# A change to a kernel

A Trainium2 kernel in Tile. Each change is traced through the code before it is run; then its result is given, and at the end why.

## The inputs

From the reference program:

~~~python
D_MODEL = 1024
BATCH = 1
SEQ = 1024
DEPTH = 1
DEC_BATCH = 1
DEC_SEQ = 64
PAST_LEN = 512
CHUNK = 64
Q_BLOCK = 128
EPS = 1e-6
MLA_HEADS = 4
Q_LORA = 384
KV_LORA = 256
QK_NOPE = 128
QK_ROPE = 64
QK_DIM = QK_NOPE + QK_ROPE
V_DIM = 128
ROPE_THETA = 10000.0
MLA_WIDTH = MLA_HEADS * V_DIM
GLA_HEADS = 4
GLA_DK = 64
GLA_DV = 128
GLA_GATE_RANK = 16
GLA_TAU = 16.0
GLA_WIDTH = GLA_HEADS * GLA_DV
MIX_WIDTH = MLA_WIDTH + GLA_WIDTH
IN_SPLITS = (Q_LORA, KV_LORA, QK_ROPE, GLA_HEADS * GLA_DK, GLA_HEADS * GLA_DK, GLA_WIDTH, GLA_GATE_RANK, GLA_WIDTH)
IN_COLS = Q_LORA + KV_LORA + QK_ROPE + 2 * GLA_HEADS * GLA_DK + GLA_WIDTH + GLA_GATE_RANK + GLA_WIDTH
D_FF = 4 * D_MODEL
kernel_name = 'hymba_mla_gla_adaln_stream_step'
_drawn_inputs = setup_inputs
def setup_inputs(seed: int = 0) -> dict:
    key = jax.random.key(seed)
    ks = jax.random.split(key, 28)
    def nrm(k, shape, s):
        return jax.random.normal(k, shape, jnp.float32) * s
    def gain(k, shape):
        return 1.0 + 0.02 * jax.random.normal(k, shape, jnp.float32)
    return {
        'x_prompt': nrm(ks[0], (BATCH, SEQ, D_MODEL), 1.0),
        'x_sample': nrm(ks[1], (DEC_BATCH, DEC_SEQ, D_MODEL), 1.0),
        'cache_mla_latent': nrm(ks[2], (DEPTH, DEC_BATCH, PAST_LEN, KV_LORA), 1.0),
        'cache_mla_krope': nrm(ks[3], (DEPTH, DEC_BATCH, PAST_LEN, QK_ROPE), 1.0),
        'state_gla': nrm(ks[4], (DEPTH, DEC_BATCH, GLA_HEADS, GLA_DK, GLA_DV), 1.0),
        'c_prompt': nrm(ks[5], (BATCH, D_MODEL), 1.0),
        'c_sample': nrm(ks[6], (DEC_BATCH, D_MODEL), 1.0),
        'w_ada': nrm(ks[7], (DEPTH, D_MODEL, 6 * D_MODEL), D_MODEL ** -0.5),
        'b_ada': nrm(ks[8], (DEPTH, 6 * D_MODEL), 0.02),
        'g_norm1': gain(ks[9], (DEPTH, D_MODEL)),
        'w_in': nrm(ks[10], (DEPTH, D_MODEL, IN_COLS), D_MODEL ** -0.5),
        'g_q_lora': gain(ks[11], (DEPTH, Q_LORA)),
        'w_uq': nrm(ks[12], (DEPTH, Q_LORA, MLA_HEADS * QK_DIM), Q_LORA ** -0.5),
        'g_kv_lora': gain(ks[13], (DEPTH, KV_LORA)),
        'w_ukv': nrm(ks[14], (DEPTH, KV_LORA, MLA_HEADS * (QK_NOPE + V_DIM)), KV_LORA ** -0.5),
        'g_q_head': gain(ks[15], (DEPTH, QK_DIM)),
        'g_k_head': gain(ks[16], (DEPTH, QK_DIM)),
        'w_gate_up': nrm(ks[17], (DEPTH, GLA_GATE_RANK, GLA_HEADS * GLA_DK), GLA_GATE_RANK ** -0.5),
        'b_gate_up': nrm(ks[18], (DEPTH, GLA_HEADS * GLA_DK), 0.1),
        'g_gla_out': gain(ks[19], (DEPTH, GLA_WIDTH)),
        'w_out': nrm(ks[20], (DEPTH, MIX_WIDTH, D_MODEL), MIX_WIDTH ** -0.5),
        'g_norm2': gain(ks[21], (DEPTH, D_MODEL)),
        'w_up': nrm(ks[22], (DEPTH, D_MODEL, D_FF), D_MODEL ** -0.5),
        'w_down': nrm(ks[23], (DEPTH, D_FF, D_MODEL), D_FF ** -0.5),
    }
def setup_inputs(seed=0):
    import zlib
    import numpy as np
    out = dict(_drawn_inputs(seed))
    spreads = {}
    factors = {'cache_mla_krope': 4.311,
     'g_norm1': 3.115,
     'g_q_lora': 24.199,
     'g_kv_lora': 7.148,
     'g_q_head': 25.071,
     'g_k_head': 23.158,
     'g_gla_out': 22.333,
     'g_norm2': 10.261}
    for name, (base, spread) in spreads.items():
        noise = np.random.default_rng([zlib.crc32(name.encode()), seed]).standard_normal(out[name].shape)
        drawn = base * np.exp(spread * noise) if base else spread * noise
        out[name] = __import__('jax').numpy.asarray(drawn.astype(out[name].dtype))
    for name, factor in factors.items():
        out[name] = (out[name] * factor).astype(out[name].dtype)
    return out
~~~

## The kernel

This version passes the check below. Parts that the changes do not touch are left out, as marked.

~~~python
from contextlib import ExitStack
import numpy as np
import concourse.bass as bass
import concourse.tile as tile
from concourse import mybir
from concourse.masks import make_identity
from concourse._compat import with_exitstack
F32 = mybir.dt.float32
F32R = mybir.dt.float32r
I32 = mybir.dt.int32
AF = mybir.ActivationFunctionType
ALU = mybir.AluOpType
AX = mybir.AxisListType
PSUM = bass.MemoryType.PSUM
DRAM = bass.MemoryType.DRAM
P = 128
D = 1024
KT = D // P
SEQ = 1024
DEC = 64
PAST = 512
TOK = SEQ + DEC
H = 4
# ... lines 24 to 26 left out
TILES = [(i * P, P) for i in range(8)] + [(SEQ, DEC)]
HT = TOK // 2
CHUNKS = [(0, 384), (384, 384), (768, 320)]
# ... lines 30 to 32 left out
class Stream:
    def __init__(self, gen):
        self.gen, self.ready, self.cond = gen, 0.0, None
def interleave(gens, rest=()):
    t = 0.0
    streams = [g if isinstance(g, Stream) else Stream(g) for g in gens]
    for s in streams:
        s.ready = 0.0
    while any(s not in rest for s in streams):
        able = [s for s in streams if s.cond is None or s.cond()]
        assert able, "streams wait for each other"
        ready = [s for s in able if s.ready <= t]
        if not ready:
            t = min(s.ready for s in able)
            continue
        s = ready[0]
        try:
            pe, wait, s.cond = next(s.gen)
            t += pe
            s.ready = t + wait
# ... lines 53 to 56 left out
def layer(ctx: ExitStack, tc: tile.TileContext, I, O):
    nc = tc.nc
    ACT, DVE, POOL, PE, SP = nc.scalar, nc.vector, nc.gpsimd, nc.tensor, nc.sync
# ... lines 60 to 66 left out
    def tp_bank():
        return psT.tile([P, 512], F32, name="tp")
    def g_bank():
        return psG.tile([P, 512], F32, name="g")
    def mm3(out, ah, al, bh, bl, first, last, more=False):
        PE.matmul(out, lhsT=ah, rhs=bh, start=first, stop=False, skip_group_check=more)
        PE.matmul(out, lhsT=ah, rhs=bl, start=False, stop=False, skip_group_check=more)
        PE.matmul(out, lhsT=al, rhs=bh, start=False, stop=last, skip_group_check=more)
    def heads(ap):
        return ap.rearrange("p (h t) -> p h t", h=H)
    def split(hi, lo, src, eng):
        ACT.copy(hi, src)
        eng.tensor_tensor(out=lo, in0=src, in1=f32(hi), op=ALU.subtract)
    def sub(out, a, b, eng):
        eng.tensor_tensor(out=out, in0=a, in1=b, op=ALU.subtract)
# ... lines 82 to 86 left out
    POOL.memset(mhalf, -0.5)
    scT = const.tile([P, KT, 32], F32, name="scT")
    POOL.memset(scT, 0.0)
    ones = const.tile([P, P], F32, name="ones")
    POOL.memset(ones, 1.0)
    def rstd(out, ss, n, w, inv, eps=EPS):
        POOL.tensor_scalar(out=out, in0=ss, scalar1=inv, scalar2=eps, op0=ALU.mult, op1=ALU.add)
        POOL.tensor_tensor(out=out, in0=out, in1=mhalf[:n, :w], op=ALU.pow)
    vT = const.tile([P, 91], F32, name="vT")
    pv = tp_bank()
    PE.transpose(pv[:, 0:91], vs, ident[:91, :91])
# ... lines 98 to 106 left out
    cq_d = dram.tile([P, 3, TOK], F32, name="cq_d")
    lat_d = dram.tile([P, 2, TOK], F32, name="lat_d")
    r_d = dram.tile([P, H, TOK], F32, name="r_d")
    mix_d = dram.tile([P, 8, TOK], F32, name="mix_d")
    u_d = dram.tile([7, 16, P, HT], F32, name="u_d")
    x2_d = dram.tile([P, 8, TOK], F32, name="x2_d")
    def mod_rows(m, k):
        return I["w_ada"][k * P:(k + 1) * P, m * D:(m + 1) * D]
    def mod_vec(m, wpool, tag, mpool, bank, ahead, was=None, after=3500):
        wait = 3500 if was is None else 1000
# ... lines 117 to 123 left out
        for k in range(KT):
            yield 0, wait, None
            wait = min(wait, after)
            if acc is None:
                acc = bank()
            for j in range(4):
                mm = PE.matmul(acc[32 * j:32 * j + 32, 0:256], lhsT=scT[:, k, :], rhs=was[k][:, 256 * j:256 * (j + 1)],
# ... lines 131 to 137 left out
        ACT.copy(ms, acc[:, 0:256])
        yield 0, 1000, None
        tp = tp_bank()
        for hf in range(2):
            PE.transpose(tp[:, hf * P:(hf + 1) * P], ms[:, hf * P:(hf + 1) * P], ident)
        src = tp[:, 0:256].rearrange("p (h j r) -> p j h r", h=2, r=32)[:, :, :, 0:2]
        bia = bT[:, 8 * m:8 * m + 8].rearrange("p (j h s) -> p j h s", h=2, s=1).broadcast_to([P, 4, 2, 2])
        DVE.tensor_tensor(out=modT[:, m].rearrange("p (j h) s -> p j h s", h=2), in0=src, in1=bia, op=ALU.add)
        if m in (1, 4):
            i, gT = (0, g1T) if m == 1 else (1, g2T)
            DVE.tensor_scalar(out=G12[:, i], in0=modT[:, m], scalar1=1.0, scalar2=None, op0=ALU.add)
            DVE.tensor_tensor(out=G12[:, i], in0=G12[:, i],
                              in1=gT.rearrange("p (k s) -> p k s", s=1).broadcast_to([P, KT, 2]), op=ALU.mult)
# ... lines 151 to 155 left out
    def load_group(key, src, nk, n, step=2, after=None, pool=None):
# ... lines 157 to 169 left out
        for u, (k, kn) in enumerate(units):
            ACT.copy(wh[:, k:k + kn], raws[u])
# ... lines 172 to 183 left out
    def attn_pool(name, bufs):
        return actx.enter_context(tc.tile_pool(reuse_waits="tile", name=name, bufs=bufs))
    gctx = ExitStack()
    gqkp = gctx.enter_context(tc.tile_pool(reuse_waits="tile", name="gqkp", bufs=1))
    ada = [hpool.tile([P, KT, D // 2], F32, name="ada", tag="hl"), gqkp.tile([P, KT, D // 2], F32, name="ada", tag="gqk")]
    h, gqk = {}, []
# ... lines 190 to 193 left out
    def loader():
        for j, (key, a, b) in enumerate(GROUPS):
# ... lines 196 to 199 left out
    def columns(key, m, c0, cn):
        wh, wl = groups[key]
        ms = slice(P * m, P * m + P)
        ps = mm_bank()
        for kt in range(KT):
            mm3(ps[:, :cn], wh[:, kt, ms], wl[:, kt, ms], h["h"][:, kt, c0:c0 + cn], h["l"][:, kt, c0:c0 + cn],
                kt == 0, kt == KT - 1)
            yield 480, 0, None
        return ps[:, :cn]
    def rows(key, off, n, w):
        wh, wl = groups[key]
        ps = mm_bank()
        for kt in range(KT):
            mm3(ps[:n, :w], h["h"][:, kt, off:off + n], h["l"][:, kt, off:off + n], wh[:, kt, :w], wl[:, kt, :w],
                kt == 0, kt == KT - 1)
            yield w * 1.25, 0, None
        return ps[:n, :w]
    with ExitStack() as sctx:
        xp = sctx.enter_context(tc.tile_pool(reuse_waits="tile", name="xp0", bufs=1))
        hf = xp.tile([P, KT, TOK], F32, name="hf")
        bcs = {}
        def load_x(c):
            c0, cn = CHUNKS[c]
            for k in (0, 4):
                SP.dma_start(hf[:, k:k + 4, c0:c0 + cn],
                             I["x_T"][k * P:(k + 4) * P, c0:c0 + cn].rearrange("(k p) n -> p k n", p=P))
# ... lines 226 to 237 left out
        LO = ((DVE, POOL), (POOL, POOL))
        def split_first(hf, j):
            for u in (2 * hf, 2 * hf + 1):
                wh, wl = groups[GROUPS[j][0]]
                hi, lo, raw = wh[:, 2 * u:2 * u + 2], wl[:, 2 * u:2 * u + 2], first.pop((j, u))
                mm = ACT.copy(hi, raw)
                m2 = LO[hf][j].tensor_tensor(out=lo, in0=raw, in1=f32(hi), op=ALU.subtract)
# ... lines 245 to 253 left out
        def scales(c):
            c0, cn = CHUNKS[c]
            sq = xp.tile([P, KT, 384], F32, name="sq")
            for k in (0, 4):
                mm = ACT.activation(sq[:, k:k + 4, :cn], hf[:, k:k + 4, c0:c0 + cn], AF.Square)
# ... lines 259 to 261 left out
            for n in (4, 2, 1):
                mm = (POOL if n == 4 and c == 2 else DVE).tensor_tensor(out=sq[:, 0:n, :cn], in0=sq[:, 0:n, :cn],
# ... lines 264 to 268 left out
            pm = tp_bank()
            for j, (o, n) in enumerate(blocks):
                mm = PE.matmul(pm[:n, j:j + 1], lhsT=sq[:, 0, o:o + n], rhs=ones[:, 0:1], start=True, stop=True)
# ... lines 272 to 277 left out
            for j0, j1, n in ((0, 3, P),) if c < 2 else ((0, 2, P), (2, 3, DEC)):
                pin(DVE.tensor_scalar(out=st[:n, j0:j1], in0=pm[:n, j0:j1], scalar1=1.0 / D, scalar2=EPS,
                                      op0=ALU.mult, op1=ALU.add))
                pin(POOL.tensor_tensor(out=st[:n, j0:j1], in0=st[:n, j0:j1], in1=mhalf[:n, 0:j1 - j0], op=ALU.pow))
            dg = xp.tile([P, 3, P], F32, name="dg")
            for j, (o, n) in enumerate(blocks):
                DVE.tensor_scalar(out=dg[:n, j, :n], in0=ident[:n, :n], scalar1=st[:n, j:j + 1], scalar2=None, op0=ALU.mult)
            yield 0, 1500 if c == 0 else 2000, None
            bcs[c] = g_bank()
            for j, (o, n) in enumerate(blocks):
                mm = PE.matmul(bcs[c][:, o:o + n], lhsT=ones[:n, :], rhs=dg[:n, j, :n], start=True, stop=True)
# ... lines 289 to 291 left out
        def spans(c):
            c0, cn = CHUNKS[c]
            return [(s, a, b) for s, (a, b) in enumerate(((c0, min(c0 + cn, SEQ)), (SEQ, c0 + cn))) if a < b]
        def parts(k, a, b):
            split(h["h"][:, k, a:b], h["l"][:, k, a:b], hf[:, k, a:b], DVE if k % 2 and b > 384 else DVE)
        def normed(c):
            c0, cn = CHUNKS[c]
            bc = bcs.pop(c)
            for k in range(KT):
                yield 600, 0, has(f"mod 1 {k // 4}")
                for s, a, b in spans(c):
                    x = hf[:, k, a:b]
                    DVE.scalar_tensor_tensor(out=x, in0=x, scalar=G12[:, 0, k, s:s + 1], in1=bc[:, a - c0:b - c0],
                                             op0=ALU.mult, op1=ALU.mult)
                parts(k, c0, c0 + cn)
# ... lines 307 to 310 left out
        def start():
# ... lines 312 to 318 left out
            acc = g_bank()
# ... lines 320 to 333 left out
            for n in "hl":
                h[n] = hpool.tile([P, KT, TOK + 2], F32R, name="h" + n)
# ... lines 336 to 340 left out
        def scale_rows(hf, acc, ks):
            for k in ks:
                for j in range(4):
                    mm = PE.matmul(acc[32 * j:32 * j + 32, 0:P], lhsT=scT[:, k, :], rhs=ada[hf][:, k, P * j:P * j + P],
                                   start=(k == 0), stop=(k == KT - 1), tile_position=(0, 32 * j))
                    if PINS[hf]:
                        tc.keep_in_program_order(mm)
        def scale_end(hf, acc):
            ms = dp.tile([P, 256], F32, name="lat", bufs=1)[:, 0:P]
            mm = ACT.copy(ms, acc[:, 0:P])
            if PINS[hf]:
                tc.keep_in_program_order(mm)
            tp = tp_bank()
            mm = PE.transpose(tp[:, 0:P], ms, ident)
            if PINS[hf]:
                tc.keep_in_program_order(mm)
            ks = slice(4 * hf, 4 * hf + 4)
            def wide(v):
                return v.rearrange("p (k s) -> p k s", s=1).broadcast_to([P, 4, 2])
            m1, G1 = modT[:, 1, ks], G12[:, 0, ks]
            DVE.tensor_tensor(out=m1, in0=tp[:, 0:P].rearrange("p (j r) -> p j r", r=32)[:, :, 0:2],
                              in1=wide(bT[:, 8 + 4 * hf:12 + 4 * hf]), op=ALU.add)
            DVE.tensor_scalar(out=G1, in0=m1, scalar1=1.0, scalar2=None, op0=ALU.add)
            DVE.tensor_tensor(out=G1, in0=G1, in1=wide(g1T[:, ks]), op=ALU.mult)
            done.add(f"mod 1 {hf}")
        PINS = (True, False)
        def scale():
            yield 0, 0, has("mod 1 0")
            acc = g_bank()
            for k in range(0, KT, 2):
                scale_rows(1, acc, (k, k + 1))
# ... lines 372 to 378 stand in the diff
            yield from mod_vec(0, rawp, "raw", dp, mm_bank, 3, after=1500)
            sh = modT[:, 0]
            split(h["h"][:, :, TOK:], h["l"][:, :, TOK:], sh, DVE)
            done.add("shift")
            for c in range(3):
                c0, cn = CHUNKS[c]
                yield 2000, 0, has(f"qk {c}")
                for k in range(KT):
                    for s, a, b in spans(c):
                        x, s1 = hf[:, k, a:b], sh[:, k, s:s + 1]
                        if k % 2:
                            DVE.tensor_scalar(out=x, in0=x, scalar1=s1, scalar2=None, op0=ALU.add)
                        else:
                            ACT.activation(h["h"][:, k, a:b], x, AF.Identity, bias=s1)
                            DVE.scalar_tensor_tensor(out=h["l"][:, k, a:b], in0=x, scalar=s1, in1=f32(h["h"][:, k, a:b]),
                                                     op0=ALU.add, op1=ALU.subtract)
# ... lines 395 to 400 stand in the diff
            for hf in range(2):
                for i, g, m, ps in banks:
                    yield 0, 0, has(f"half {hf} {g}", f"h 0 {hf}")
                    wh, wl = groups[f"A{g}"]
                    ms = slice(P * m, P * m + P)
                    for kt in range(4 * hf, 4 * hf + 4):
                        mm3(ps, wh[:, kt, ms], wl[:, kt, ms], h["h"][:, kt, c0:c0 + cn], h["l"][:, kt, c0:c0 + cn],
# ... lines 408 to 414 stand in the diff
                    yield 600, 1000, has(f"A{g}", f"h {c}", *(["shift"] if c == 2 else []))
# ... lines 416 to 430 stand in the diff
        weights = Stream(loader())
        interleave([start(), scale(), first_groups(), weights, shifts(), qk()], rest=(weights,))
    gqk = gqk[0]
    with gctx:
        big = gctx.enter_context(tc.tile_pool(reuse_waits="tile", name="big", bufs=1))
        gw = gctx.enter_context(tc.tile_pool(reuse_waits="tile", name="gw", bufs=2))
        sm = gctx.enter_context(tc.tile_pool(reuse_waits="tile", name="smg", bufs=2))
        gkv_bc = dp.tile([P, 256], F32, name="gkv_bc", bufs=1)
        SP.dma_start(gkv_bc, I["g_kv_lora"].broadcast_to([P, 256]))
        bcum = big.tile([P, 2, TOK], F32, name="bcum")
        wg = big.tile([33, 256], F32, name="wg")
        POOL.memset(wg, 0.0)
        ACT.dma_start(wg[0:16], I["w_gate_up"])
        SP.dma_start(wg[32:33], I["b_gate_up"])
        glrT = [big.tile([33, 384], F32, name=f"glrT{j}") for j in range(2)]
        for t in glrT:
            POOL.memset(t[0:32], 0.0)
            POOL.memset(t[32:33], 1.0)
        masks = big.tile([P, 7, 64], I32, name="masks")
# ... lines 450 to 459 stand in the diff
                SP.dma_start(SBk[2][64 * j:64 * j + 64, p, P * j:P * j + P], I["state_gla"][2 * p + j])
        gvs = {}
        def main():
            yield 0, 0, has("B0")
            for c in range(3):
                c0, cn = CHUNKS[c]
                tl = [(i, off, n) for i, (off, n) in enumerate(TILES) if c0 <= off < c0 + cn]
                for i, off, n in tl:
                    if i >= 4:
                        yield 1000, 0, has(f"gla {i - 4}")
                    ps = yield from rows("B0", off, n, 264)
                    gvs[i] = gw.tile([P, 512], F32, name="gv", bufs=4)
                    ACT.copy(gvs[i][:n, 0:264], ps)
                yield 1500, 0, has("B1")
                glr = glrT[c % 2]
                for part in (tl[:1], tl[1:]) if c == 0 else (tl,):
                    for i, off, n in part:
                        ps = yield from rows("B1", off, n, 264)
                        DVE.tensor_copy(gvs[i][:n, 264:512], ps[:, 0:248])
                        gl = sm.tile([P, 16], F32, name="gl")
                        DVE.tensor_copy(gl[:n], ps[:, 248:264])
                        tp = tp_bank()
                        PE.transpose(tp[0:16, 0:n], gl[:n], ident[:n, :n])
                        DVE.tensor_copy(glr[0:16, off - c0:off - c0 + n], tp[0:16, 0:n])
                    t0, tn = part[0][1], sum(n for _, _, n in part)
                    for p in range(2):
                        z = g_bank()
                        PE.matmul(z[:, :tn], lhsT=wg[:, p * P:(p + 1) * P], rhs=glr[:, t0 - c0:t0 - c0 + tn],
                                  start=True, stop=True)
                        a = gw.tile([P, 384], F32, name="sq")
                        ACT.activation(a[:, :tn], z[:, :tn], AF.Abs)
                        ACT.activation(a[:, :tn], a[:, :tn], AF.Exp, scale=-1.0)
                        ACT.activation(a[:, :tn], a[:, :tn], AF.Ln, bias=1.0)
                        DVE.scalar_tensor_tensor(out=a[:, :tn], in0=z[:, :tn], scalar=0.0, in1=a[:, :tn],
                                                 op0=ALU.min, op1=ALU.subtract)
                        for i, off, n in part:
                            DVE.tensor_tensor_scan(bcum[:, p, off:off + n], ones[:, :n], a[:, off - t0:off - t0 + n],
                                                   0.0, op0=ALU.mult, op1=ALU.add)
                    done.update(f"gates {i}" for i, _, _ in part)
            done.update(("end B0", "end B1"))
            for g in range(2):
                yield 2000, 0, has(f"C{g}")
                for m in range(2):
                    for (c0, cn) in CHUNKS:
                        ps = yield from columns(f"C{g}", m, c0, cn)
                        r = gw.tile([P, 384], F32, name="cq")
                        (ACT.copy if c0 else DVE.tensor_copy)(r[:, :cn], ps)
                        SP.dma_start(r_d[:, 2 * g + m, c0:c0 + cn], r[:, :cn])
                done.add(f"end C{g}")
        def latents():
            yield 2000, 0, has("D1")
            for i in (8, 0, 1, 2, 3, 4, 5, 6, 7):
                off, n = TILES[i]
                s = i == 8
                ps = yield from rows("D1", off, n, 320)
                cn_ = dp.tile([P, 256], F32, name="cn")
                s2 = dp.tile([P, 2], F32, name="s2")
                ACT.activation(cn_[:n], ps[:, 0:256], AF.Square, accum_out=s2[:n, 0:1])
                rstd(s2[:n, 1:2], s2[:n, 0:1], n, 1, 1.0 / 256)
                DVE.tensor_scalar(out=cn_[:n], in0=ps[:, 0:256], scalar1=s2[:n, 1:2], scalar2=None, op0=ALU.mult)
                ki = 12 if s else i
                ACT.copy(kraw[:n, ki], ps[:, 256:320])
                lat = dp.tile([P, 256], F32, name="lat", bufs=1)
                DVE.tensor_tensor(out=lat[:n], in0=cn_[:n], in1=gkv_bc[:n], op=ALU.mult)
                ol, ok = (O["lat_s"], O["kr_s"]) if s else (O["lat_p"], O["kr_p"])
                oo = 0 if s else off
                ACT.dma_start(ol[oo:oo + n], lat[:n])
                SP.dma_start(ok[oo:oo + n], kraw[:n, ki])
                tails.append((i, off, n, cn_))
                while len(tails) > (0 if i == 7 else 1):
                    j, o2, n2, c2 = tails.pop(0)
                    tp = tp_bank()
                    for b in range(2):
                        PE.transpose(tp[:, b * P:b * P + n2], c2[:n2, b * P:(b + 1) * P], ident[:n2, :n2])
                    cl = dp.tile([P, 2, P], F32, name="cl", bufs=1)
                    for b in range(2):
                        ACT.activation(cl[:, b, :n2], tp[:, b * P:b * P + n2], AF.Copy, scale=gkvT[:, b:b + 1])
                    SP.dma_start(lat_d[:, :, o2:o2 + n2], cl[:, :, :n2])
                    done.add(f"lat {j}")
                    yield 220, 1500, None
            done.add("end D1")
        tails = []
        def gla():
            rot = 0
# ... lines 544 to 575 stand in the diff
                ready = [prep(halves[0])]
                be = sm.tile([P, 2], F32, name="be")
                DVE.tensor_scalar(out=be, in0=b[:, :, n - 1], scalar1=1.0 / 16, scalar2=None, op0=ALU.mult)
                E1 = gw.tile([P, 2, P], F32, name="E1")
                ACT.activation(E1[:, :, :n], b, AF.Exp, scale=1.0 / 16)
                kk = gw.tile([P, 2, P], F32, name="kk")
                for p in range(2):
                    ACT.activation(kk[:, p, :n], b[:, p], AF.Exp, bias=be[:, p:p + 1], scale=-1.0 / 16)
                return q, k, prep, pr, halves, ready, E1, kk
            begun = None
            for i, (off, n) in enumerate(TILES):
                smp = i == 8
                if begun is None:
                    yield 0, 500, has(f"gates {i}")
                    begun = begin(i)
                    yield 0, 1500, None
                gv = gvs[i]
                sb_old, sb_new = (SBk[2], SBk[1]) if smp else (SBk[i % 2], SBk[(i + 1) % 2])
                q, k, prep, pr, halves, ready, E1, kk = begun
                begun = None
                dq = g_bank()
                for p in range(2):
                    PE.matmul(dq[:n, 2 * p:2 * p + 2], lhsT=pr[:, p, :n], rhs=indi, start=True, stop=True)
                dg = sm.tile([P, 4], F32, name="dg")
                DVE.tensor_copy(dg[:n], dq[:n, 0:4])
                ST = gw.tile([P, H, P], F32, name="ST")
                for hd in range(H):
# ... lines 603 to 614 stand in the diff
                        if i + 1 < len(TILES) and f"gates {i + 1}" in done:
                            begun = begin(i + 1)
                    else:
                        begun[5].append(begun[2](begun[4][1]))
# ... lines 619 to 626 stand in the diff
                        masks[:n, mlv, :n // 2].rearrange("p (o b h) -> p o b h", o=1, h=hf).broadcast_to([n, H, nb, hf]),
                        scv[:n].rearrange("p c j (b h) -> p (c j) b h", h=hf)[:, :, :nb])
                    yield 440, 1800, None
                    if lv == 0:
                        tp = tp_bank()
                        for p in range(2):
                            PE.transpose(tp[:n, P * p:P * p + P], kk[:, p, :n], ident)
                        kt_ = gw.tile([P, 256], F32, name="kt_", bufs=1)
                        ACT.copy(kt_[:n], tp[:n, 0:256])
                    if lv == 2:
                        sp = g_bank()
                        for p in range(2):
                            PE.matmul(sp[:, 256 * p:256 * p + 256], lhsT=kt_[:n, P * p:P * p + P],
                                      rhs=gv[:n, 256 * p:256 * p + 256], start=True, stop=True)
                        for p in range(2):
                            for j in range(2):
                                ps, cs = slice(64 * j, 64 * j + 64), slice(P * j, P * j + P)
                                src = sp[ps, 256 * p + P * j:256 * p + P * j + P]
                                if i == 0:
                                    ACT.copy(sb_new[ps, p, cs], src)
                                else:
                                    DVE.scalar_tensor_tensor(out=sb_new[ps, p, cs], in0=sb_old[ps, p, cs],
                                                             scalar=E1[ps, p, n - 1:n], in1=src,
                                                             op0=ALU.mult, op1=ALU.add)
                        if i >= 7:
                            dst = O["st_s"] if smp else O["st_p"]
                            for p in range(2):
                                for j in range(2):
                                    SP.dma_start(dst[2 * p + j], sb_new[64 * j:64 * j + 64, p, P * j:P * j + P])
                    if lv == 3 and tail is not None:
# ... lines 657 to 659 left out
                for p in range(2):
                    if i != 0:
                        PE.matmul(o[:n, 256 * p:256 * p + 256], lhsT=qe[:, p, :n], rhs=sb_old[:, p, :],
                                  start=True, stop=False)
                    for j in range(2):
                        hd = 2 * p + j
                        PE.matmul(o[:n, P * hd:P * hd + P], lhsT=ST[:n, hd, :n], rhs=gv[:n, P * hd:P * hd + P],
                                  start=(i == 0), stop=(i == 0 or j == 1))
                og = gw.tile([P, 512], F32, name="og", bufs=1)
                s4 = sm.tile([P, 8], F32, name="s4")
                for hd in range(H):
# ... lines 671 to 673 left out
                DVE.tensor_tensor(out=heads(og)[:n], in0=heads(o)[:n],
                                  in1=s4[:n, 4:8].rearrange("p (h t) -> p h t", t=1).broadcast_to([n, H, P]), op=ALU.mult)
                def tail(off=off, n=n, og=og):
                    tp = tp_bank()
                    for hd in range(H):
                        PE.transpose(tp[:, P * hd:P * hd + n], og[:n, P * hd:P * hd + P], ident[:n, :n])
                    mo = gw.tile([P, H, P], F32, name="mog", bufs=1)
                    for hd in range(H):
                        ACT.activation(mo[:, hd, :n], tp[:, P * hd:P * hd + n], AF.Copy, scale=gglT[:, hd:hd + 1])
                    SP.dma_start(mix_d[:, 4:8, off:off + n], mo[:, :, :n])
# ... lines 684 to 688 left out
        def gates():
            yield 0, 2000, has("end C1", "gla out")
            for i, (off, n) in enumerate(TILES):
                r, mx = (gw.tile([P, 512], F32, name="gv", bufs=4) for _ in range(2))
                SP.dma_start(heads(r)[:, :, :n], r_d[:, :, off:off + n])
                SP.dma_start(heads(mx)[:, :, :n], mix_d[:, 4:8, off:off + n])
# ... lines 695 to 697 left out
                (DVE if i % 2 else DVE).tensor_tensor(out=r, in0=r, in1=mx, op=ALU.mult)
                SP.dma_start(mix_d[:, 4:8, off:off + n], r)
# ... lines 700 to 708 left out
    SP.dma_start(grow[:, 0], I["g_q_head"][:, P:192].broadcast_to([P, 64]))
    ACT.dma_start(grow[:, 1], I["g_k_head"][:, P:192].broadcast_to([P, 64]))
    def rotary_table(tab, w):
        SP.dma_start(tab, I["k_rope_tab"].rearrange("p t (c d) -> p t c d", d=64))
        t = tab.rearrange("p t c d -> p (t c) d")
        POOL.tensor_tensor(out=t, in0=t, in1=grow[:, w:w + 1].broadcast_to([P, 16, 64]), op=ALU.mult)
    rotary_table(tabk, 1)
    class KV:
        def __init__(self, pool, w):
            tg = "" if w == 512 else "s"
            self.kh = pool.tile([P, H, w], F32R, name="kh" + tg)
            self.kl = pool.tile([P, H, w], F32R, name="kl" + tg)
            self.kr = pool.tile([P, H, w], F32R, name="kr" + tg)
            self.v = pool.tile([P, (w + P - 1) // P, H, P], F32, name="v" + tg)
    def get_T(pool, src, nb, off, n, tag):
        raw = pool.tile([P, nb, P], F32, name=tag, bufs=2)
        SP.dma_start(raw[:, :, :n], src[:, :, off:off + n])
        return raw
    def split_T(pool, raw, nb, n, tag):
        ch = pool.tile([P, nb, P], F32R, name=tag + "h", bufs=2 if nb == 2 else 1)
        cl = pool.tile([P, nb, P], F32R, name=tag + "l", bufs=2 if nb == 2 else 1)
        ACT.copy(ch[:, :, :n], raw[:, :, :n])
        DVE.tensor_tensor(out=cl[:, :, :n], in0=raw[:, :, :n], in1=f32(ch[:, :, :n]), op=ALU.subtract)
        return ch, cl
    def keys_values(lh, ll, ki, tab, n, kv, slot):
        ukh, ukl = groups["UK"]
        kn = kw.tile([P, H, P], F32, name="kn")
# ... lines 736 to 740 left out
        POOL.tensor_tensor(out=a[:n, 0], in0=kraw[:n, ki], in1=tabk[:n, tab, 0], op=ALU.mult)
        POOL.tensor_tensor(out=t_[:n, 0], in0=kraw[:n, ki], in1=tabk[:n, tab, 1], op=ALU.mult)
        DVE.tensor_tensor(out=R[:n, 0, :, 0:32], in0=a[:n, :, 0:32].broadcast_to([n, 2, 32]),
                          in1=t_[:n, :, 32:64].broadcast_to([n, 2, 32]), op=ALU.subtract)
        POOL.tensor_tensor(out=R[:n, 0, :, 32:64], in0=a[:n, :, 32:64].broadcast_to([n, 2, 32]),
                           in1=t_[:n, :, 0:32].broadcast_to([n, 2, 32]), op=ALU.add)
        kr = kw.tile([P, H, P], F32, name="krt", bufs=1)
        for g in range(2):
            pk = g_bank()
# ... lines 750 to 758 left out
        POOL.tensor_scalar(out=ss[:n, 4:8], in0=ss[:n, 0:4], scalar1=ss[:n, 8:9], scalar2=192 * EPS, op0=ALU.add, op1=ALU.add)
        POOL.tensor_tensor(out=ss[:n, 4:8], in0=ss[:n, 4:8], in1=mhalf[:n], op=ALU.pow)
        rs = ss[:n, 4:8].rearrange("p (h o) -> p h o", o=1).broadcast_to([n, H, P])
        DVE.tensor_tensor(out=kn[:n], in0=kn[:n], in1=rs, op=ALU.mult)
        DVE.tensor_tensor(out=kr[:n], in0=R[:n].rearrange("p t d c -> p t (d c)").broadcast_to([n, H, P]),
                           in1=rs, op=ALU.mult)
        cs = slice(P * slot, P * slot + n)
        yield 0, 4500, None
        tp = heads(tp_bank())
        for hd in range(H):
            PE.transpose(tp[:, hd, :n], kn[:n, hd], ident[:n, :n])
        ACT.activation(kv.kh[:, :, cs], tp[:, :, :n], AF.Copy, scale=gkhT)
        DVE.scalar_tensor_tensor(out=kv.kl[:, :, cs], in0=tp[:, :, :n], scalar=gkhT, in1=f32(kv.kh[:, :, cs]),
                                 op0=ALU.mult, op1=ALU.subtract)
        yield 450, 800, None
        tp = heads(tp_bank())
        for hd in range(H):
            PE.transpose(tp[:, hd, :n], kr[:n, hd], ident[:n, :n])
        ACT.copy(kv.kr[:, :, cs], tp[:, :, :n])
        DVE.tensor_tensor(out=kv.kr[64:P, :, cs], in0=tp[64:P, :, :n], in1=f32(kv.kr[64:P, :, cs]), op=ALU.subtract)
        yield 450, 600, None
    qts = {}
    def queries(i, ch, cl_, n, tab):
        uqh, uql = groups["UQ"]
        qn = qw.tile([P, H, 192], F32, name="qn")
        ss = aw.tile([P, 8], F32, name="ssq", bufs=4)
        sq = qw.tile([P, 192], F32, name="qsq", bufs=1)
        for g in range(2):
            pq = g_bank()
# ... lines 788 to 795 left out
        qr = qw.tile([P, H, 2, 64], F32, name="qr", bufs=1)
        a = qw.tile([P, H, 64], F32, name="qa", bufs=1)
        t_ = qw.tile([P, H, 64], F32, name="qt", bufs=1)
        cs = tabq[:n, tab:tab + 1, 0].broadcast_to([n, H, 64])
        sn = tabq[:n, tab:tab + 1, 1].broadcast_to([n, H, 64])
        DVE.tensor_tensor(out=a[:n], in0=qn[:n, :, P:192], in1=cs, op=ALU.mult)
        DVE.tensor_tensor(out=t_[:n], in0=qn[:n, :, P:192], in1=sn, op=ALU.mult)
        def half(t, o):
            return t[:n, :, o:o + 32].rearrange("p h (o c) -> p h o c", o=1).broadcast_to([n, H, 2, 32])
        DVE.tensor_tensor(out=qr[:n, :, :, 0:32], in0=half(a, 0), in1=half(t_, 32), op=ALU.subtract)
        POOL.tensor_tensor(out=qr[:n, :, :, 32:64], in0=half(a, 32), in1=half(t_, 0), op=ALU.add)
        POOL.tensor_scalar(out=ss[:n, 4:8], in0=ss[:n, 0:4], scalar1=192.0 / 192 ** 2, scalar2=epsq[:n, i:i + 1],
                           op0=ALU.mult, op1=ALU.add)
        POOL.tensor_tensor(out=ss[:n, 4:8], in0=ss[:n, 4:8], in1=mhalf[:n], op=ALU.pow)
        qh = aw.tile([P, H, P], F32R, name="qh")
        ql = aw.tile([P, H, P], F32R, name="ql")
        qrh = aw.tile([P, H, P], F32R, name="qrh")
        qrl = aw.tile([P, H, P], F32R, name="qrl")
        yield 0, 4000, None
        tp = heads(tp_bank())
        for hd in range(H):
            PE.transpose(tp[:, hd, :n], qn[:n, hd, 0:P], ident[:n, :n])
        ACT.activation(qh[:, :, :n], tp[:, :, :n], AF.Copy, scale=gqhT)
        DVE.scalar_tensor_tensor(out=ql[:, :, :n], in0=tp[:, :, :n], scalar=gqhT, in1=f32(qh[:, :, :n]),
                                 op0=ALU.mult, op1=ALU.subtract)
        yield 0, 800, None
        tp = heads(tp_bank())
        for hd in range(H):
            PE.transpose(tp[:, hd, :n], qr[:n, hd].rearrange("p d c -> p (d c)"), ident[:n, :n])
        ACT.copy(qrh[:, :, :n], tp[:, :, :n])
        DVE.tensor_tensor(out=qrl[:, :, :n], in0=tp[:, :, :n], in1=f32(qrh[:, :, :n]), op=ALU.subtract)
        qts[i] = (qh, ql, qrh, qrl, ss)
        yield 0, 800, None
    mos = {}
    def attend(i, hd, n, off, kvs, nkeys, masked):
        qh, ql, qrh, qrl, rq = qts[i]
# ... lines 832 to 834 left out
        for c in range(nch):
# ... lines 836 to 838 left out
            banks.append((sp, w))
            for j, (x, y) in enumerate(((qh, kv.kh), (qh, kv.kl), (ql, kv.kh), (qrh, kv.kr), (qrl, kv.kr))):
                PE.matmul(sp[:n, :w], lhsT=x[:, hd, :n], rhs=y[:, hd, :w], start=(j == 0), stop=(j == 4))
# ... lines 842 to 847 left out
        DVE.scalar_tensor_tensor(out=st[:n, 2:3], in0=st[:n, 0:1], scalar=-1.0, in1=rq[:n, 4 + hd:5 + hd],
                                 op0=ALU.mult, op1=ALU.mult)
        pr = [aw.tile([P, 512], F32, name="prob", bufs=4) for c in range(nch)]
        for c, (sp, w) in enumerate(banks):
            ACT.activation(pr[c][:n, :w], sp[:n, :w], AF.Exp, bias=st[:n, 2:3], scale=rq[:n, 4 + hd:5 + hd],
# ... lines 853 to 858 left out
        op = g_bank()
        nkt = (nkeys + P - 1) // P
        prev = None
        def pv(args):
            pt, k0, kn_ = args
            for k in range(kn_):
                kt = k0 + k
                kw = min(P, nkeys - P * kt)
                PE.matmul(op[:n, 0:P], lhsT=pt[:kw, k, :n], rhs=kvs[kt // 4].v[:kw, kt % 4, hd],
                          start=(kt == 0), stop=(kt == nkt - 1))
        for k0 in range(0, nkt, 4):
            kn_ = min(4, nkt - k0)
            tp = heads(tp_bank())
            pt = aw.tile([P, 4, P], F32, name="pt", bufs=3)
            full = 0
            for k in range(kn_):
                kw = min(P, nkeys - P * (k0 + k))
                PE.transpose(tp[:kw, k, :n], pr[k0 // 4][:n, P * k:P * k + kw], ident[:n, :n])
                full += kw == P
            if full:
                (ACT.copy if k0 == 0 else DVE.tensor_copy)(pt[:, :full, :n], tp[:, :full, :n])
# ... lines 880 to 888 left out
        if i not in mos:
            mos[i] = aw.tile([P, H, P], F32, name="mo")
        ACT.activation(mos[i][:n, hd], op[:n, 0:P], AF.Copy, scale=st[:n, 6:7])
# ... lines 892 to 895 left out
    ORDER = [8] + list(range(8))
    def attended(i):
        return lambda: state["done"].get(i, 0) == H
    def past_keys():
        kvS.append(KV(kvA, 512))
        kvN.append(KV(kvA, 64))
        for t in range(4):
# ... lines 903 to 905 left out
            tp = tp_bank()
            for b in range(2):
                PE.transpose(tp[:, b * P:(b + 1) * P], lt[:, b * P:(b + 1) * P], ident)
# ... lines 909 to 911 left out
            ACT.copy(lh, v)
            DVE.tensor_tensor(out=ll, in0=v, in1=f32(lh), op=ALU.subtract)
# ... lines 914 to 916 left out
    def new_keys(i):
        off, n = TILES[i]
        yield 0, 0, has(f"lat {i}")
        lraw = get_T(kw, lat_d, 2, off, n, "latr")
# ... lines 921 to 928 left out
    def keys_stream():
        for i in range(8):
            if i == 0:
                kvs.append(KV(kvB, 512))
            if i == 4:
                yield 0, 2000, attended(8)
                kvs.append(KV(kvA, 512))
            yield from new_keys(i)
    def queries_stream():
        for w, i in enumerate(ORDER):
            off, n = TILES[i]
            yield 0, 0, has("UQ")
            craw = get_T(qw, cq_d, 3, off, n, "cqr")
# ... lines 942 to 945 left out
            for hd in range(H):
                units.append((i, hd))
        qctx.close()
        done.add("proj end")
    def worker():
        while True:
# ... lines 952 to 954 left out
            i, hd = units.pop(0)
            off, n = TILES[i]
# ... lines 957 to 959 left out
            if i == 8:
                yield from attend(i, hd, n, off, [kvS[0], kvN[0]], PAST + DEC, False)
            else:
                yield from attend(i, hd, n, off, kvs, off + P, True)
            state["done"][i] = state["done"].get(i, 0) + 1
            if state["done"][i] == H:
                yield 0, 700, None
                tp = heads(tp_bank())
                for hd in range(H):
# ... lines 969 to 977 left out
    def wo_loader(blocks, new, wait=4000):
# ... lines 979 to 1002 left out
    HW = HT // 2
# ... lines 1004 to 1006 left out
    def out_early():
        yield 1000, 0, has("wo 4")
        mixh.append(wctx.enter_context(tc.tile_pool(reuse_waits="tile", name="mixh", bufs=1, side="right")))
        mh, ml = mix_pair()
        mixh.append((mh, ml))
        ks = ((0, 3), (3, 3), (6, 2))
# ... lines 1013 to 1041 left out
    def query_main():
# ... lines 1043 to 1054 left out
        for g in range(3):
            yield 2000, 0, has(f"Q{g}")
            for c in (2, 0, 1):
                c0, cn = CHUNKS[c]
                ps = yield from columns(f"Q{g}", 0, c0, cn)
# ... lines 1060 to 1070 left out
    with tc.tile_pool(reuse_waits="tile", name="qp", bufs=2) as qp:
# ... lines 1072 to 1075 left out
    DVE.tensor_scalar(out=epsq[:, 0:8], in0=mscq[:, 0:8], scalar1=EPS / 384.0, scalar2=EPS * EPS, op0=ALU.mult, op1=ALU.add)
    DVE.tensor_scalar(out=epsq[:DEC, 8:9], in0=mscq[:DEC, 8:9], scalar1=EPS / 384.0, scalar2=EPS * EPS,
                      op0=ALU.mult, op1=ALU.add)
# ... lines 1079 to 1100 left out
        POOL.tensor_tensor(out=X[21][:, :, hs], in0=X[21][:, :, hs], in1=X[22][:, :, hs], op=ALU.add)
        sub(X[12][:, :, hs], X[12][:, :, hs], X[22][:, :, hs], eng or POOL)
        POOL.tensor_tensor(out=X[12][:, :, hs], in0=X[12][:, :, hs], in1=X[11][:, :, hs], op=ALU.add)
# ... lines 1104 to 1109 left out
        sums = {}
# ... lines 1111 to 1207 left out
    def bank():
        rr[0] += 1
        return (mm_bank, mm_bank, mm_bank, mm_bank, tp_bank, tp_bank, g_bank, g_bank)[rr[0] % 8]()
    with ExitStack() as uctx:
        def pool(name, bufs):
            return uctx.enter_context(tc.tile_pool(reuse_waits="tile", name=name, bufs=bufs))
# ... lines 1214 to 1329 left out
                acc[j, n] = st2_.tile([P, HT], F32, name="sc") if n == "21" else sq_.tile([P, HT], F32, name="st")
# ... lines 1331 to 1381 left out
                    s, s2 = st2_.tile([P, HT], F32, name="sc"), sq_.tile([P, HT], F32, name="st")
# ... lines 1383 to 1390 left out
                    s4 = st2_.tile([P, HT], F32, name="sc")
# ... lines 1392 to 1430 left out
    with ExitStack() as dctx:
        PRODUCTS = (0, 2, 3, 6, 1, 5, 4)
        STEPS = [(i, j) for i in PRODUCTS for j in range(16)]
        def pool(name, bufs=1):
            return dctx.enter_context(tc.tile_pool(reuse_waits="tile", name=name, bufs=bufs))
# ... lines 1436 to 1533 left out
        def out(i, m, h, b):
# ... lines 1535 to 1537 left out
            for s, c0, c1 in SPANS:
                c0, c1 = max(c0, h * HW), min(c1, h * HW + HW)
# ... lines 1540 to 1545 left out
def _tables():
# ... lines 1547 to 1551 left out
    masks = np.zeros((P, 7, 64), np.int32)
# ... lines 1553 to 1555 left out
        hf = 64 >> lv
# ... lines 1557 to 1574 left out
    arrays, I, O = {}, {}, {}
# ... lines 1576 to 1587 left out
        I[name] = nc.dram_tensor("in_" + name, a.shape, mybir.dt.from_np(a.dtype), kind="ExternalInput").ap()
# ... lines 1589 to 1598 left out
~~~

## The check

Each version is built for the chip and then run in the instruction-level simulator with its race detector on. The run must end, and the outputs must be finite and agree with the reference within bounds. A version can fail by a data race, a semaphore race, a deadlock, NaN or inf, wrong values, a read of memory that it has not written, or a refusal by the build. The simulator fills memory that was never written with NaN and refuses most reads of bytes that still belong to an earlier tile. Tile gives a tile its slot at its first write; tiles of one tag take their slots in the order in which the code first writes them, while other ready work may be reordered; a deadlock over slots is found when the kernel is built.

## Change 1, to the kernel above

~~~diff
--- before.py
+++ after.py
@@ -372,7 +372,7 @@
                 yield 300, 0, None
             scale_end(1, acc)
             yield 100, 0, None
-            gqk.append(gqkp.tile([P, 4, TOK], F32, name="gqk"))
+            gqk.append(gqkp.tile([P, 4 * TOK], F32, name="gqk"))
         def shifts():
             yield 0, 1000, has("half 1 1", "h 1")
             load_x(2)
@@ -395,6 +395,12 @@
                     if k % 2:
                         split(h["h"][:, k, c0:c0 + cn], h["l"][:, k, c0:c0 + cn], hf[:, k, c0:c0 + cn], POOL)
                     yield 0, 300, None
+        def qk_place(r, a, b):
+            if a == SEQ:
+                return gqk[0][:, 4 * SEQ + DEC * r:4 * SEQ + DEC * r + DEC]
+            return gqk[0][:, 4 * a:4 * b].rearrange("p (i r t) -> p r i t", r=4, t=P)[:, r]
+        def by_tile(v, a):
+            return v if a == SEQ else v.rearrange("p (i t) -> p i t", t=P)
         def qk():
             c0, cn = CHUNKS[0]
             banks = [(2 * g + m, g, m, mm_bank()[:, :cn]) for g in range(2) for m in range(2)]
@@ -408,7 +414,8 @@
                             kt == 0, kt == KT - 1)
                         yield 480, 0, None
                     if hf:
-                        ACT.activation(gqk[0][:, i, c0:c0 + cn], ps, AF.Copy, scale=0.125 if g == 0 else 1.0)
+                        ACT.activation(qk_place((i + 2) % 4, c0, c0 + cn), by_tile(ps, c0), AF.Copy,
+                                       scale=0.125 if g == 0 else 1.0)
             done.add("qk 0")
             for c, (c0, cn) in list(enumerate(CHUNKS))[1:]:
                 for g in range(2):
@@ -416,15 +423,17 @@
                     scale = 0.125 if g == 0 else 1.0
                     for m in range(2):
                         ps = yield from columns(f"A{g}", m, c0, cn + (2 if c == 2 else 0))
-                        qk = gqk[0][:, 2 * g + m]
+                        r = 2 * (1 - g) + m
                         if c < 2:
-                            ACT.activation(qk[:, c0:c0 + cn], ps, AF.Copy, scale=scale)
+                            ACT.activation(qk_place(r, c0, c0 + cn), by_tile(ps, c0), AF.Copy, scale=scale)
                             continue
                         add = xp.tile([P, 2], F32, name="add", bufs=2)
                         DVE.tensor_scalar(out=add, in0=ps[:, cn:], scalar1=scale, scalar2=None, op0=ALU.mult)
                         for s, a, b in spans(c):
-                            ACT.activation(qk[:, a:b], ps[:, a - c0:b - c0], AF.Identity, bias=add[:, s:s + 1], scale=scale)
-                        DVE.tensor_scalar(out=qk[:, 0:c0], in0=qk[:, 0:c0], scalar1=add[:, 0:1], scalar2=None, op0=ALU.add)
+                            ACT.activation(qk_place(r, a, b), by_tile(ps[:, a - c0:b - c0], a), AF.Identity,
+                                           bias=add[:, s:s + 1], scale=scale)
+                        old = qk_place(r, 0, c0)
+                        DVE.tensor_scalar(out=old, in0=old, scalar1=add[:, 0:1], scalar2=None, op0=ALU.add)
                     if c == 2:
                         done.add(f"end A{g}")
                 done.add(f"qk {c}")
@@ -450,10 +459,9 @@
         ACT.dma_start(masks, I["gla_masks"])
         indi = big.tile([P, 2], F32, name="indi")
         ACT.dma_start(indi, I["gla_ind"])
-        KL = [big.tile([P, 2, P], F32, name=f"KL{j}") for j in range(3)]
-        QL = [big.tile([P, 2, 2, 64], F32, name=f"QL{j}") for j in range(3)]
+        KQ = [big.tile([P, 512], F32, name=f"KQ{j}") for j in range(3)]
         SBk = [big.tile([P, 2, 256], F32, name=f"SB{i}") for i in range(3)]
-        for t in KL + QL + SBk:
+        for t in KQ + SBk:
             POOL.memset(t, 0.0)
         for p in range(2):
             for j in range(2):
@@ -544,32 +552,24 @@
             tail = None
             def begin(i):
                 off, n = TILES[i]
-                q = gqk[:, 0:2, off:off + n]
-                k = gqk[:, 2:4, off:off + n]
+                kq = gqk[:, 4 * off:4 * off + 4 * n]
+                k, q = (kq[:, 2 * n * r:2 * n * r + 2 * n].rearrange("p (c t) -> p c t", c=2) for r in range(2))
                 b = bcum[:, :, off:off + n]
-                def role(ap, r, hf):
-                    return ap.rearrange("p c (b r h) -> p c b r h", r=2, h=hf)[:, :, :, r]
-                def flat(ap, hf):
-                    return ap.rearrange("p c (b h) -> p c b h", h=hf)
+                def roles(t, hf):
+                    return bass.AP(t.tensor, t.offset, [list(t.ap[0]), [2 * n + hf, 2], [2 * hf, n // hf], [1, hf]])
                 def prep(hf):
                     nonlocal rot
-                    nb = n // (2 * hf)
-                    bs, bt = role(b, 0, hf), role(b, 1, hf)
-                    ref = bs[:, :, :, hf - 1:hf].broadcast_to([P, 2, nb, hf])
-                    ee = gw.tile([P, 2, 2, 64], F32, name="dd", bufs=3)
-                    h2 = n // 2
-                    DVE.tensor_tensor(out=flat(ee[:, 0, :, :h2], hf), in0=ref, in1=bs, op=ALU.subtract)
-                    POOL.tensor_tensor(out=flat(ee[:, 1, :, :h2], hf), in0=bt, in1=ref, op=ALU.subtract)
-                    ACT.activation(ee[:, :, :, :h2], ee[:, :, :, :h2], AF.Exp, scale=1.0 / 16)
-                    kl, ql = KL[rot % 3], QL[rot % 3]
+                    bv = b.rearrange("p c (x y) -> p c x y", y=2 * hf)
+                    ref = bv[:, :, :, hf - 1:hf].broadcast_to([P, 2, n // (2 * hf), 2 * hf])
+                    ee = gw.tile([P, 2 * P], F32, name="dd", bufs=3)[:, 0:2 * n]
+                    DVE.tensor_tensor(out=ee.rearrange("p (c x y) -> p c x y", c=2, y=2 * hf), in0=bv, in1=ref, op=ALU.subtract)
+                    ev = ee.rearrange("p (x r h) -> p r x h", r=2, h=hf)
+                    for r in range(2):
+                        ACT.activation(ev[:, r], ev[:, r], AF.Exp, scale=(-1.0 / 16, 1.0 / 16)[r])
+                    out = KQ[rot % 3][:, 0:4 * n]
                     rot += 1
-                    DVE.tensor_tensor(out=role(kl[:, :, :n], 0, hf), in0=role(k, 0, hf), in1=flat(ee[:, 0, :, :h2], hf),
-                                      op=ALU.mult)
-                    for j in range(2):
-                        ps = slice(64 * j, 64 * j + 64)
-                        (POOL if j else DVE).tensor_tensor(out=flat(ql[ps, :, j, :h2], hf), in0=role(q[ps], 1, hf),
-                                           in1=flat(ee[ps, 1, :, :h2], hf), op=ALU.mult)
-                    return kl, ql, nb
+                    DVE.tensor_tensor(out=roles(out, hf), in0=roles(kq, hf), in1=ev, op=ALU.mult)
+                    return out
                 pr = gw.tile([P, 2, P], F32, name="pr", bufs=1)
                 DVE.tensor_tensor(out=pr[:, :, :n], in0=q, in1=k, op=ALU.mult)
                 halves = [64 >> lv for lv in range(7) if 2 * (64 >> lv) <= n]
@@ -603,12 +603,12 @@
                     ACT.activation(ST[:n, hd, :n], ident[:n, :n], AF.Copy, scale=dg[:n, hd:hd + 1])
                 DVE.tensor_tensor(out=kk[:, :, :n], in0=kk[:, :, :n], in1=k, op=ALU.mult)
                 qe = gw.tile([P, 2, P], F32, name="qe", bufs=1)
-                POOL.tensor_tensor(out=qe[:, :, :n], in0=q, in1=E1[:, :, :n], op=ALU.mult)
+                DVE.tensor_tensor(out=qe[:, :, :n], in0=q, in1=E1[:, :, :n], op=ALU.mult)
                 if len(ready) == 1:
                     ready.append(prep(halves[1]))
                 yield 150, 1000, None
                 for lv, hf in enumerate(halves):
-                    kl, ql, nb = ready.pop(0)
+                    kq, nb = ready.pop(0), n // (2 * hf)
                     if lv + 2 < len(halves):
                         ready.append(prep(halves[lv + 2]))
                     elif begun is None:
@@ -619,8 +619,11 @@
                     sc = g_bank()
                     scv = sc.rearrange("p (c j t) -> p c j t", c=4, j=2)[:, 0:2]
                     for p in range(2):
-                        PE.matmul(scv[:n, p, :, :n // 2], lhsT=kl[:, p, :n], rhs=ql[:, p, :, :n // 2],
-                                  start=True, stop=True)
+                        for j in range(2):
+                            ks = kq[64 * j:64 * j + 64]
+                            PE.matmul(scv[:n, p, j, :n // 2].rearrange("p (b h) -> p b h", h=hf), lhsT=ks[:, n * p:n * p + n],
+                                      rhs=ks[:, 2 * n + n * p:3 * n + n * p].rearrange("p (b r h) -> p r b h", r=2, h=hf)[:, 1],
+                                      start=True, stop=True)
                     mlv = 6 - (hf.bit_length() - 1)
                     DVE.copy_predicated(
                         ST[:n, :, :n].rearrange("p c (b r h) -> p c b r h", r=2, h=hf)[:, :, :, 1],
~~~

### Trace

1. The diff, hunk by hunk.
- Hunk 1: `gqk` goes from [P,4,TOK] to flat [P,4*TOK], tag "gqk", same bytes.
- Hunk 2: new helpers `qk_place` and `by_tile`, giving a per-tile layout.
- Hunks 3 and 4: ACT evacuations and the DVE shift add go through `qk_place`; r=(i+2)%4 and r=2*(1-g)+m.
- Hunk 5: KL and QL (three each) are replaced by three zeroed `KQ` [P,512].
- Hunk 6: `begin` and `prep` use new `kq`, `k`, `q` views, a hand-built AP `roles`, `ee` [P,256] with tag "dd", two Exp calls and one DVE multiply.
- Hunk 7: `qe` moves from POOL to DVE; `nb` is computed locally.
- Hunk 8: two K=128 matmuls into `sc` become four K=64 matmuls on partitions 0:64 and 64:128, all in one `g_bank`.

2. Layout of `gqk`. Does every writer land where the reader looks?
- Prompt tile t holds columns 512t to 512t+512, with slot r at 512t+128r.
- The sample holds 4096+64r; r=3 ends at 4352 = 4*1088.
- Chunk 0: `gqk[0][:, 0:1536]` viewed as p r i t, then `[:, r]`, gives [P,3,128]. `by_tile(ps, 0)` is [P,3,128].
- Chunk 1: columns 1536:3072, same shapes.
- Chunk 2: the spans are (768,1024) and (1024,1088). The first gives columns 3072:4096 as [P,2,128] from `ps[:, 0:256]`. The second gives [P,64] from `ps[:, 256:320]`.
- `old = qk_place(r, 0, 768)` is [P,6,128] over tiles 0 to 5, the same tokens as the former `qk[:, 0:c0]`.
- Slots: i=2g+m, so g=0 (scale 0.125, q) gives r=2,3 and g=1 gives r=0,1. `2*(1-g)+m` gives the same.
- The reader takes `k` at offset 0 and `q` at 2n inside `kq`. For tile 8 that is 4096:4352 with n=64.
Writers and readers agree, and all 4352 columns are written before `gla` reads them.

3. The exponent in `prep`. Does `ee` match the old values?
- `bv` is p c x y with y=2hf, and `ref` is element hf-1 of each block, as in the old `bs[..., hf-1]`.
- `ee = bv - ref` fills all 2n columns at flat index c*n + x*2hf + y.
- `ev` is "p (x r h) -> p r x h", where x has 2n/(2hf) = n/hf entries spanning both c.
- r=0 uses scale -1/16, giving exp((ref-bs)/16). r=1 uses +1/16, giving exp((bt-ref)/16). Both equal the old ones.
- `bcum` is a running sum of non-positive terms, so both exponents are at most 0 and nothing overflows.

4. The AP `roles`: dims [2n+hf, 2], [2hf, n/hf], [1, hf].
- r=0 covers offsets x*2hf+h, the first halves of the k region 0:2n.
- r=1 starts at 2n+hf, the second halves of the q region.
- n=128, hf=64: r=0 covers 0:64 and 128:192; r=1 covers 320:384 and 448:512. The largest index is 511.
- n=128, hf=1: r=1 starts at 257, step 2, 128 entries, last 511.
- n=64, hf=32: r=1 starts at 160, step 64, 2 entries, last 255 = 4n-1.
- The shape [P,2,n/hf,hf] equals that of `ev`. The largest later step is 320, below the row of 512, so no later dim steps a whole row.
The pattern stays inside both tensors and within one partition.

5. Stale contents of `KQ`. Each level writes only half of the columns; can old data reach `ST`?
- `POOL.memset(t, 0.0)` covers all 512 columns, so every read is of written, finite data.
- `lhsT=ks[:, n*p:n*p+n]` also reads second-half k columns. These hold zeros, another level's values, or for tile 8 (columns 0:128) values left from the n=128 layout.
- An lhsT column feeds only its own output row. `copy_predicated` selects by `masks`, whose construction is left out. The old `kl` carried stale second halves in the same way, and the selection has to exclude those rows for the right result.
- The rhs for p=0 is columns 2n:3n and for p=1 is 3n:4n, with `[:, 1]` taking second halves: exactly what `roles` r=1 wrote.
- Rotation: at most three `prep` results are live. At lv, `prep(lv+2)` writes slot (lv+2)%3 while lv and lv+1 hold the other two.
The values are unchanged in exact terms.

6. Contraction per head. Formerly `ql[ps, :, j]` was zero off its 64 partitions, so one K=128 matmul gave both heads. Now j picks partitions 64j:64j+64 for lhsT and rhs alike, and the sum is the same. The outputs at 128p+64j, width n/2, are columns 0:64, 64:128, 128:192 and 192:256. Each has `start=True, stop=True`. The Trainium skill, "PSUM — Partial Sum Buffer", states that the start flag clears written-bits and leaves data, so earlier outputs survive. Accumulation raises no fault.

7. Row tiles sharing one bank. Do the four matmuls collide?
- `sc = g_bank()` is one [P,512] fp32 tile, 2 KiB per partition, one bank.
- The Trainium skill, "TensorE: Matmul & The Clock Gate", states that the row position comes from the operands' start partition, and that small-K matmuls in distinct row groups run concurrently, starting a few ns apart.
- Issue order for tile 0, lv=0: (p0,j0) rows 0:64, (p0,j1) rows 64:128, (p1,j0) rows 0:64, (p1,j1) rows 64:128. Consecutive matmuls alternate row tiles.
- All write `scv[:n, ...]`: partitions 0:128 (quadrants 0 to 3), or 0:64 for tile 8. The bank and quadrants are the same; only the columns differ.
- The Trainium skill, "PSUM — Partial Sum Buffer", states that different row tiles may not access one bank at the same time, that software must synchronize them, and that such writes raised the collision error at four or more fp32 columns. Here each writes 64 or 32.
- Two TensorE instructions under Tile get queue order only. In-order start and end does not prevent overlap. No printed line puts a wait between j=0 and j=1.
The old code had one full-height tile per matmul and no such pair. The new code has an unordered bank conflict at the first level of tile 0 and at every later level.

8. Remaining places.
- `qe` on DVE: both SBUF inputs start at partition 0, a legal form.
- The new DVE ops in `prep` start all inputs at partition 0, so there is no quadrant mismatch.
- Space: KL plus QL was 3*(1024+1024) bytes and KQ is 3*2048; `ee` stays 1024 bytes. No growth.
- Tag "dd" keeps bufs=3, with one tile per `prep`, consumed inside it.
- The rhs has two free dims and the DVE ops three. At hf=1 the rhs is a stride-2 read of SBUF, element-aligned.
- The removed POOL ops carried only Tile-generated waits, which are regenerated from the new accesses.

9. Weighing. Layout, exponents, bounds and space all close. The one fault is step 7: matmuls from row tiles 0 and 64 write the same bank and quadrants of `sc` back to back with nothing ordering them. It is structural and is met at the first GLA level. The numbers would be right if the conflict went unreported, and a builder refusal is a second possibility that the printed lines do not show. The forecast is a PSUM bank conflict reported by the race detector.

Verdict before the run: it fails with a data race (chance of passing: 22 in 100).

### Result

The version failed with a data race.

~~~text
PsumBankConflict: PSUM bank conflict (core 0): PE WRITE(g_1140) and the earlier PE WRITE(g_1140) both use PSUM bank 7, partitions 0-31, and nothing orders them: the earlier instruction is PE instruction #551 and engine PE is only synchronized with PE instructions through #532. PSUM collision: two Tensor Engine matmuls from different row tiles (stationary operands at SBUF partitions 0 and 64, tiling mode 64x128) write the same PSUM bank quadrant (partitions 0-127 and 0-127) without ordering. The PE array runs different row tiles of one tiling mode concurrently; on trn2 this is NRT error 1004 (PSUM_COLLISION) at 4 or more fp32 columns per matmul and silently wrong sums at 1-2 columns.
Prior Instruction I-1141 :  PE Matmult wait:S[DVE_49]>=151 out=[dt.float32@g_1140_set:[[512, 128], [1, 64]]] in=[dt.float32@KQ0_903_set+320:[[512, 64], [1, 64]], dt.float32@KQ0_903_set:[[512, 64], [1, 128]]] start_tensor_calc=True stop_tensor_calc=True tile_size=(64, 128) tile_position=(0, 0) 
Current Instruction I-1142 :  PE Matmult out=[dt.float32@g_1140_set+64:[[512, 128], [1, 64]]] in=[dt.float32@KQ0_903_set+33088:[[512, 64], [1, 64]], dt.float32@KQ0_903_set+32768:[[512, 64], [1, 128]]] start_tensor_calc=True stop_tensor_calc=True tile_size=(64, 128) tile_position=(64, 0) 
~~~

## Trying a fix

Step 7 found this fault: bank 7 is the single `sc`, here `g_1140`, and I-1141 (position 0, columns from 0) and I-1142 (position 64, columns from 64) are p=0 with j=0 and j=1. Each row tile needs its own bank.

~~~diff
--- before.py
+++ after.py
@@ -617,17 +617,18 @@
                     else:
                         begun[5].append(begun[2](begun[4][1]))
-                    sc = g_bank()
-                    scv = sc.rearrange("p (c j t) -> p c j t", c=4, j=2)[:, 0:2]
-                    for p in range(2):
-                        for j in range(2):
-                            ks = kq[64 * j:64 * j + 64]
+                    mlv = 6 - (hf.bit_length() - 1)
+                    for j in range(2):
+                        sc = g_bank()
+                        scv = sc.rearrange("p (c j t) -> p c j t", c=4, j=2)[:, 0:2]
+                        ks = kq[64 * j:64 * j + 64]
+                        for p in range(2):
                             PE.matmul(scv[:n, p, j, :n // 2].rearrange("p (b h) -> p b h", h=hf), lhsT=ks[:, n * p:n * p + n],
                                       rhs=ks[:, 2 * n + n * p:3 * n + n * p].rearrange("p (b r h) -> p r b h", r=2, h=hf)[:, 1],
                                       start=True, stop=True)
-                    mlv = 6 - (hf.bit_length() - 1)
-                    DVE.copy_predicated(
-                        ST[:n, :, :n].rearrange("p c (b r h) -> p c b r h", r=2, h=hf)[:, :, :, 1],
-                        masks[:n, mlv, :n // 2].rearrange("p (o b h) -> p o b h", o=1, h=hf).broadcast_to([n, H, nb, hf]),
-                        scv[:n].rearrange("p c j (b h) -> p (c j) b h", h=hf)[:, :, :nb])
+                        STj = ST[:n, :, :n].rearrange("p (c j) t -> p c j t", j=2)[:, :, j]
+                        DVE.copy_predicated(
+                            STj.rearrange("p c (b r h) -> p c b r h", r=2, h=hf)[:, :, :, 1],
+                            masks[:n, mlv, :n // 2].rearrange("p (o b h) -> p o b h", o=1, h=hf).broadcast_to([n, 2, nb, hf]),
+                            scv[:n, :, j].rearrange("p c (b h) -> p c b h", h=hf)[:, :, :nb])
                     yield 440, 1800, None
                     if lv == 0:
~~~

Each `g` tile now receives matmuls from one row tile only, and its slot is reused only after its own `copy_predicated`, which waits for them. Each `sc` tile is read before the next is written in code order, so the split adds no deadlock over slots. Heads j and j+2 keep their columns. The risks are the split four-dimensional operands and a fault in the new layout that the conflict stopped from showing; both look smaller than the chance of a pass. Chance of passing: 82 in 100.

The patched version passed the check.

The pass confirms that one `g` tile per `j` clears the reported conflict and that no second fault stood behind it in the simulator; the patched version was not run on a chip. The patch cures the fault: each tile `sc` now takes matmuls from one row tile. It gives up the single `g` tile and the single `copy_predicated` per level, with two of each now, and keeps the rest of the change. A bank for each row tile is one way to meet the rule; a wait between the writes of the two row tiles is another. The slot count of the pool behind `g_bank` is left out, but the patch does not rest on it: a reused slot waits for the `copy_predicated` that reads the earlier tile. Its parts were not tested alone.

## Why change 1 failed

The rule that decides the case is in the message and in the Trainium skill, "PSUM — Partial Sum Buffer": different row tiles must not write one bank and quadrant at once, disjoint columns or not. Before the change, `sc` took only full-height matmuls, with zeros in `ql` separating the heads. By both sources, 64 fp32 columns per matmul is above the threshold for error 1004, so a chip would be harmed too.

The trace in hindsight. Step 7 decided the case, and it holds.

The result settles the doubt of step 9: the build accepted the kernel and the race detector reported the conflict. The conflict "at every later level" follows from the code but was not run in the failing version, since the run stopped at the first.

Step 5 gives the slot as `(lv+2)%3`, which is not true of every tile: `rot` runs on from tile to tile, so tile 1 starts at slot 1 after the seven `prep` calls of tile 0. Three consecutive `prep` results still take three different slots, so its conclusion stands. Step 5 also rested on the left-out construction of `masks`. The patched version leaves `qk_place`, `roles` and `KQ` unchanged, and its pass supports steps 2 to 5 in the simulator.

To carry over. When a change splits a full-height matmul into matmuls whose operands start at different partitions, check whether two row tiles write the same PSUM bank and quadrant with no wait between them; disjoint output columns do not make that safe.
